# A change to a kernel

A Trainium2 kernel in raw Bass. Each change is traced through the code before it is run; then its result is given, and at the end why.

## The inputs

From the reference program:

~~~python
D_MODEL = 2048
BATCH = 1
SEQ = 256
DEPTH = 1
N_BRANCH = 4
BRANCH_W = 1024
POOL_W = BRANCH_W
POOL_WINDOWS = (2, 4, 8, 16)
POOL_GROUPS = len(POOL_WINDOWS)
POOL_GW = POOL_W // POOL_GROUPS
SGU_W = BRANCH_W
SGU_HEADS = 8
SGU_HD = SGU_W // SGU_HEADS
CHUNK = 128
N_Q_HEADS = 16
N_KV_HEADS = 2
Q_PER_KV = N_Q_HEADS // N_KV_HEADS
HEAD_DIM = 64
ATTN_W = N_Q_HEADS * HEAD_DIM
KV_W = N_KV_HEADS * HEAD_DIM
WINDOW = 128
BLOCK = 128
NUM_BUCKETS = 32
MAX_DISTANCE = 128
CONV_W = BRANCH_W
CONV_K = 31
ALPHA = (2 * DEPTH) ** 0.25
BETA = (8 * DEPTH) ** -0.25
LN_EPS = 1e-5
IN_SPLITS = (POOL_W, POOL_W,
             SGU_W, SGU_W, SGU_W,
             ATTN_W, KV_W, KV_W, ATTN_W,
             2 * CONV_W, CONV_W,
             N_BRANCH * D_MODEL)
D_IN = sum(IN_SPLITS)
SPLIT_POINTS = [int(p) for p in np.cumsum(IN_SPLITS)[:-1]]
GRID_W = 64
CTX_LEN = 256
HEAD_DIM_2 = 128
N_GROUPS = 4
HEADS_PER_GROUP = D_MODEL // (N_GROUPS * HEAD_DIM_2)
Q_BLOCK = 128
def setup_inputs(seed=0):
    out = dict(first_inputs(seed))
    for name, value in second_inputs(seed + 1).items():
        if name != "x":
            out[name + "_2"] = value
    return out
def setup_inputs(seed=0):
    import zlib
    import numpy as np
    out = dict(_drawn_inputs(seed))
    spreads = {}
    factors = {'pool_scale': 6.865,
     'sgu_ln_g': 8.0,
     'sgu_ln_b': 8.0,
     'sgu_b': 5.784,
     'attn_sinks': 8.0,
     'rel_bias': 6.721,
     'conv_b': 8.0,
     'conv_ln_g': 8.0,
     'conv_ln_b': 8.0,
     'g_attn_2': 8.0,
     'g_ffn_2': 4.424,
     'na_rpb_2': 8.0,
     'gqa_gq_2': 8.0,
     'gqa_gk_2': 8.0,
     'mla_gq_2': 8.0,
     'mla_gkv_2': 8.0,
     'diff_lq1_2': 3.697,
     'diff_lk1_2': 3.157,
     'diff_lq2_2': 5.384,
     'diff_lk2_2': 8.0,
     'diff_gsub_2': 8.0,
     'g_final_2': 2.735}
    for name, (base, spread) in spreads.items():
        noise = np.random.default_rng([zlib.crc32(name.encode()), seed]).standard_normal(out[name].shape)
        drawn = base * np.exp(spread * noise) if base else spread * noise
        out[name] = jnp.asarray(drawn.astype(out[name].dtype))
    for name, factor in factors.items():
        out[name] = (out[name] * factor).astype(out[name].dtype)
    return out
~~~

## The kernel

This version passes the check below. Parts that the changes do not touch are left out, as marked.

~~~python
import math
from contextlib import ExitStack
import numpy as np
import concourse.bass as bass
from concourse import mybir
F32 = mybir.dt.float32
F32R = mybir.dt.float32r
ALU = mybir.AluOpType
ACT = mybir.ActivationFunctionType
AX = mybir.AxisListType.X
BASE = 16512
KB = 1024
# ... lines 13 to 21 left out
XT, CT, ALL = (0, 1), (2, 3), (0, 1, 2, 3)
class Marks:
    def __init__(self):
        self.value, self.count, self.seen = {}, {}, set()
    def inc(self, sem, *key, by=1):
        n = self.count.get(id(sem), 0) + by
        self.count[id(sem)] = n
        assert key not in self.seen, key
        self.seen.add(key)
        assert self.value.get(key, (sem, n)) == (sem, n), key
        self.value[key] = (sem, n)
        return sem, by
# ... lines 34 to 43 left out
        self.eng, self.marks, self.dry, self.upto = eng, marks, dry, {}
    def wait_ge(self, *key):
        if self.dry:
            return
        sem, n = self.marks.value[key]
        if self.upto.get(id(sem), 0) < n:
            self.upto[id(sem)] = n
            self.eng.wait_ge(sem, n)
# ... lines 52 to 75 left out
        row, col = (t // 64).astype(np.float32), (t % 64).astype(np.float32)
# ... lines 77 to 84 left out
def flat(ap):
    return ap.rearrange("p a b -> p (a b)")
def f32(ap):
    return ap.bitcast(F32)
class Strip:
    def __init__(self, name, src, kts, ncols, stat, tbs, evac):
        self.name, self.src, self.kts, self.ncols = name, src, kts, ncols
        self.stat, self.tbs, self.evac = stat, tbs, evac
def program(nc, I, out):
    ctx = ExitStack()
    with ctx:
        sems = {}
        def S(name):
            if name not in sems:
                sems[name] = ctx.enter_context(nc.semaphore(name))
            return sems[name]
        def at(name, off, shape, dt=F32):
            assert off % 32 == 0
            return nc.alloc_sbuf_tensor_at(name, shape, dt, offset=BASE + off)
# ... lines 104 to 110 left out
        oFY = o; o += 16 * KB
        oMG = o; o += 16 * KB
        oR1 = o; o += 26 * KB
# ... lines 114 to 123 left out
        sg = at("sg", oSG, [128, 2, 512])
        acc = at("acc", oAC, [128, 2, 512])
        small_at = [oSM]
        def small(name, shape, dt=F32):
            n = 4
            for s in shape[1:]:
                n *= s
            t = at(name, small_at[0], shape, dt)
# ... lines 132 to 138 stand in the diff
        rope_off = small_at[0]
        ropeA = small("ropeA", [128, 2, 2, 128])
# ... lines 141 to 146 left out
        rs = small("rs", [128, 24])
# ... lines 148 to 153 left out
        acx = small("acx", [128, 2, 16])
# ... lines 155 to 158 left out
        scr_x1 = dram("scr_x1", [128, 2, 2048])
# ... lines 160 to 185 left out
        glT = at("glT", oR1 + 8 * KB, [128, 8, 286])
        d_o = at("d_o", oR1, [128, 8, 256])
# ... lines 188 to 200 left out
        x1 = at("x1", oR2, [128, 2, 2048])
        lnr = [at("lnr0", oS1, [128, 2048]), at("lnr1", oSW, [128, 2048])]
        hch = at("hch", oFY, [128, 16, 256], F32R)
# ... lines 204 to 211 stand in the diff
        rt = at("rt", oR1 + 24 * KB, [128, 512])
        pps = [at("pp", oR1 + 20 * KB, [128, 2, 512]), at("ppb", oS1, [128, 2, 512])]
# ... lines 214 to 220 left out
        gq_q = at("gq_q", M1, [128, 2, 4, 128])
# ... lines 222 to 238 left out
        x2 = at("x2", oMG, [128, 2, 2048])
        gta = at("gta", oSW, [128, 2, 512])
        x2p = at("x2p", M0, [128, 2, 2048])
        sqj = at("sqj", oFY + 2 * KB, [128, 2, 512])
        gst = at("gst", oEX, [16, 2, 128])
        fh, fl = at("fh", oFX, [128, 16, 256], F32R), at("fl", oFX + 16 * KB, [128, 16, 256], F32R)
# ... lines 245 to 251 stand in the diff
        gfx = at("gfx", oSG, [128, 2, 512])
        gfy = at("gfy", oFX, [128, 2, 2048])
        col, rows_of, r = {}, [], 0
        for name, src, n in (("c", I["c_2"].rearrange("a (r p) -> (a r) p", p=128), 16),
                             ("cc", I["c_ctx_2"].rearrange("(r p) -> r p", p=128), 16),
                             ("ga", I["g_attn_2"].rearrange("a (r p) -> (a r) p", p=128), 16),
                             ("gf", I["g_ffn_2"].rearrange("a (r p) -> (a r) p", p=128), 16),
                             ("cb", I["conv_b"].rearrange("a (r p) -> (a r) p", p=128), 8),
                             ("sb", I["sgu_b"][0], 8),
# ... lines 261 to 266 left out
        def pcol(name, k=0, n=1):
            return par[:, col[name] + k:col[name] + k + n]
        strips, by_name = [], {}
        def strip(name, src, kts, ncols, stat, tbs, evac, need=(), ktneed=None):
# ... lines 271 to 324 left out
        def win2(name, c0, n, tbs, evac, ktneed=None):
            strip(name, W2[:, c0:c0 + n], range(16), n, st2, tbs, evac, ktneed=ktneed)
        CTN = (("hcT", 1, 7), ("sq1", 1))
        win2("nkc", 512, 512, CT, ("copy", lambda tb: flat(na_k[:, tb, :, :]), CTN), lambda kt, tb: ("hcl", 1, kt // 2))
        win2("nvc", 1024, 512, CT, ("copy", lambda tb: na_v[:, tb, :], ()))
        win2("nq", 0, 512, XT, ("copy", lambda tb: flat(na_q[:, tb, :, :]), (("hxT", 7),)),
# ... lines 331 to 337 stand in the diff
        win2("dfk", 3904, 512, ALL, ("copy", lambda tb: flat(df_k[:, tb, :, :]), (("pv", "gq", 2), ("pv", "gq", 3))))
        win2("dfq", 3392, 512, XT, ("copy", lambda tb: flat(df_q[:, tb, :, :]), ()))
# ... lines 340 to 400 left out
        E = {s.name: s.end for s in strips}
# ... lines 402 to 432 left out
        slots = [(0, 1) if len(rows) == 2 else (p % 2,) for p, (_, rows, _) in enumerate(pieces)]
# ... lines 434 to 445 left out
        B = {}
# ... lines 447 to 456 left out
        B["glT"] = [E["dg1"] + 2 + f // 2 for f in range(8)]
# ... lines 458 to 464 stand in the diff
        B["qk"] = [E["q1"] + 2 + f for f in range(5)]
        B["heads"] = [E["cg1"] + 6 + 10 * g for g in range(4)]
        B["yC"] = [E["bD3"] + 1 + f for f in range(4)]
# ... lines 468 to 474 stand in the diff
        B["gq"] = [E["gkv"] + 10, E["gkv"] + 12, E["gkv"] + 15, E["gkv"] + 17]
# ... lines 476 to 489 left out
        M = Marks()
        bank_of, sum_beat = {}, {}
        def side(*key):
            return banks[bank_of.get(key, 4)]
        def main_ps(s, tb):
            return banks[main_bank[s.name, tb]][:, 0:s.ncols]
        M = Marks()
        bank_of = {}
        def side(*key):
            return banks[bank_of.get(key, 4)]
# ... lines 500 to 527 left out
        def pool(eng, dry):
            W = Waits(eng, M, dry)
            beat = [0]
            def until(b):
                while beat[0] < b:
                    yield
            def power(t, n, *key):
                W.wait_ge("var", *key)
                eng.tensor_tensor(t, t, mhalf[:, 0:n], ALU.pow).then_inc(*M.inc(S("rstd"), "rstd", *key))
# ... lines 537 to 657 left out
            def na_bias():
                for h in range(4):
# ... lines 660 to 666 stand in the diff
                        W.wait_ge("biased", h - 2, 1)
                    for r in range(4):
                        src = bass.AP(tensor=scr_na.tensor, offset=(h * 15 + 7 - r) * 128 + 63,
                                      ap=[[60 * 128 - 1, 64], [128, 4], [1, 64]])
                        eng.dma_start(nab[n][(r % 2) * 64:(r % 2) * 64 + 64, r // 2, :, :], src) \
                            .then_inc(*M.inc(S(f"nab_in{n}"), "nab", h, r, by=16))
# ... lines 673 to 691 left out
                        power(sx[:, 10 + x:11 + x], 1, "df", h, x)
# ... lines 693 to 699 stand in the diff
                    yield from until(B["gT"][r] + 1)
                    W.wait_ge("gst", r)
                    eng.dma_start(scr_gate[r].rearrange("(c p) -> c p", p=128), gst[:, r, :]) \
                        .then_inc(*M.inc(S("gate_out"), "gate", r, by=16))
# ... lines 704 to 739 left out
        def act(eng, dry):
# ... lines 741 to 743 left out
            def until(b):
                while beat[0] < b:
                    yield
            def copy(dst, src):
                return eng.activation(dst, src, ACT.Copy)
# ... lines 749 to 859 left out
            def qk1():
                for k in range(5):
                    yield from until(B["qk"][k] + 1)
                    for i in range(2):
                        f = 2 * k + i
                        W.wait_ge("qkT", f)
                        dst = q_n[:, :, f, :] if f < 8 else kd[:, :, f - 8, :, :].rearrange("p t a b -> p t (a b)")
                        copy(dst, side("qkT", f)[:, 0:256].rearrange("p (t c) -> p t c", t=2)) \
                            .then_inc(*M.inc(S("qk1"), "qk", f))
            def heads1(g):
# ... lines 870 to 874 left out
                for bq in range(2):
                    for hh in range(4):
                        p = pb[:, hh, 0:128] if bq == 0 else pb[:, hh, 128:384]
                        n = 4 * bq + hh
                        eng.activation(p, p, ACT.Exp, bias=sx[:, 1, n:n + 1], scale=1.0,
                                       accum_out=sx[:, 2, n:n + 1]).then_inc(*M.inc(S("exp1"), "exp1", g, bq, hh))
# ... lines 881 to 887 stand in the diff
                            W.wait_ge("pv1", 0, g)
                        elif g >= 2:
                            W.wait_ge("pv1", 1, g - 2)
                        elif u == 0:
                            W.wait_ge("yT", "D", 3)
# ... lines 893 to 909 stand in the diff
                    W.wait_ge("ctn", tb)
                    if tb:
# ... lines 912 to 919 stand in the diff
                for tb in range(2):
                    yield from until(B["x1"] + 3 + 2 * tb)
                    W.wait_ge("x1", tb)
# ... lines 923 to 930 stand in the diff
                    n, r = len(src), src[0].shape[1]
                    W.wait_ge("T", key, i)
                    copy(dst, side("T", key, i)[0:r, 0:n * 128].rearrange("p (t c) -> p t c", t=n)) \
                        .then_inc(*M.inc(S("heads_T"), "Tc", key, i))
            def attend(c, h, b, scale, dst, bias=False):
# ... lines 936 to 939 left out
                for x in range(2):
                    src = pp[:, x, :] if bias else side("lg", c, h, x)[:, :]
# ... lines 942 to 1014 left out
            def ot_high():
                for h in range(8):
                    yield from until(B["ot"][h])
                    W.wait_ge("acc", "dfv", 3)
# ... lines 1019 to 1032 stand in the diff
                    W.wait_ge("rstd", "rms3", tb)
# ... lines 1034 to 1036 left out
            def hidden():
                for s in range(11):
                    for c in range(2):
                        yield from until(E[f"fu{s}"] + 2 + c)
                        W.wait_ge("idT", s, c)
                        if s >= 6:
                            W.wait_ge("acc", "wd03", 1)
# ... lines 1044 to 1092 left out
        def dve(eng, dry):
# ... lines 1094 to 1097 left out
            def until(b):
                while beat[0] < b:
                    yield
# ... lines 1101 to 1129 left out
            def ada_end(p):
                yield from until(sum_beat[p] + 1)
# ... lines 1132 to 1140 stand in the diff
                def ev(ins, step="ev"):
# ... lines 1142 to 1311 left out
            def sgu():
                for k in range(4):
                    tb, hp = k // 2, k % 2
# ... lines 1315 to 1322 left out
            def conv():
# ... lines 1324 to 1326 left out
                eng.memset(glT[:, :, 0:30], 0.0).then_inc(*M.inc(S("conv_zero"), "conv_zero"))
# ... lines 1328 to 1330 left out
                W.wait_ge("glT", 7)
                W.wait_ge("cw")
                for k in range(31):
                    for f in range(8):
# ... lines 1335 to 1350 stand in the diff
                    y = d_y[:, tb, s * 512:(s + 1) * 512]
# ... lines 1352 to 1355 left out
                    W.wait_ge("ev", f"ds{s}", tb)
                    tt(y, y, d_g[:, tb, s * 512:(s + 1) * 512], ALU.mult).then_inc(*M.inc(S("conv_out_dve"), "y_d", k))
            def heads1(g):
# ... lines 1359 to 1388 left out
                ts(sx[:, 1, :], sx[:, 0, :], -1.0, None, ALU.mult).then_inc(*M.inc(S("soft1"), "neg1", g))
# ... lines 1390 to 1392 left out
                W.wait_ge("exp1", g)
# ... lines 1394 to 1400 stand in the diff
                    ob = side("pv1", g)[:, 256 * bq:256 * bq + 256].rearrange("p (h d) -> p h d", h=4)
                    ri = sx[:, 4, 4 * bq:4 * bq + 4].unsqueeze(2).broadcast_to([128, 4, 64])
                    od = pb[:, bq, 0:256].rearrange("p (h d) -> p h d", h=4)
                    tt(od, ob, ri, ALU.mult).then_inc(*M.inc(S("soft1"), "od1", g, bq))
                for bq in range(2):
                    cg = c_g[:, bq, 256 * g:256 * g + 256]
                    W.wait_ge("od1", g, bq)
# ... lines 1408 to 1440 stand in the diff
                    W.wait_ge("mod", row, 3)
                W.wait_ge("exb_free", 4)
                for x in range(2):
                    stt(acx[:, x, :], mod[:, 1 + 2 * x, :], 1.0, pcol("ga", 0, 16), ALU.add, ALU.mult) \
                        .then_inc(*M.inc(S("acx"), "acx", x))
                for tb in range(2):
# ... lines 1447 to 1466 stand in the diff
                    W.wait_ge("stz", 3, tb)
                    eng.bn_aggr(mvz[:, tb, :], flat(stz[:, tb, :, :])).then_inc(*M.inc(S("ln_dve"), "mvz", tb))
# ... lines 1469 to 1472 left out
                for tb in range(2):
                    W.wait_ge("rstd", "ln1", tb)
                    for c in range(2):
# ... lines 1476 to 1478 left out
                        stt(x, x, mvz[:, tb, 0:1], lnr[0][:, cs], ALU.subtract, ALU.mult) \
                            .then_inc(*M.inc(S("x1"), "x1a", tb, c))
                        W.wait_ge("x1a", tb, c)
                        stt(x, x, rs[:, 2 + tb:3 + tb], lnr[1][:, cs], ALU.mult, ALU.add) \
                            .then_inc(*M.inc(S("x1"), "x1c", tb, c))
                    M.value["x1", tb] = M.value["x1c", tb, 1]
                yield from until(B["x1"] + 6)
# ... lines 1486 to 1498 stand in the diff
                s1 = cs[:, 1, 0:hd].unsqueeze(1).broadcast_to([128, g, hd])
# ... lines 1500 to 1681 left out
            def norm2():
                e = E["o3"]
                def power_in(tb):
                    W.wait_ge("sq2", 3, tb)
                    eng.tensor_reduce(rs[:, 16 + tb:17 + tb], smx[:, 0, 0, 4 * tb:4 * tb + 4], AX, ALU.add) \
# ... lines 1687 to 1706 stand in the diff
                    tt(fl[:, 4 * q:4 * q + 4, cs], sg[:, q % 2, :].rearrange("p (k c) -> p k c", k=4),
                       f32(fh[:, 4 * q:4 * q + 4, cs]), ALU.subtract).then_inc(*M.inc(S("hT_dve"), "h2l", tb, q))
# ... lines 1709 to 1711 left out
                for n in range(4):
# ... lines 1713 to 1726 stand in the diff
                            power_in(1)
            def hidden():
                for s in range(11):
                    for c in range(2):
# ... lines 1731 to 1733 left out
                        tt(flat(idl[:, kt:kt + 2, :]), side("idT", s, c)[:, :], f32(flat(idh[:, kt:kt + 2, :])),
                           ALU.subtract).then_inc(*M.inc(S("hidden_lo"), "idl", s, c))
            def final():
                for tb in XT:
# ... lines 1738 to 1743 left out
                    W.wait_ge("rstd", "rms3", tb)
                    W.wait_ge("gx", 2, tb)
                    r = rs[:, 22 + tb:23 + tb]
                    ts(gfy[:, tb, 1024:1536], gfy[:, tb, 1024:1536], r, None, ALU.mult) \
# ... lines 1748 to 1754 stand in the diff
                lo(kp)
# ... lines 1756 to 1788 left out
        def pe(eng, dry):
# ... lines 1790 to 1792 left out
            def until(b):
                while beat[0] < b:
                    yield
            def take(key, freed, last, hold=0):
                b = min(busy, key=lambda b: (busy[b], b))
                assert busy[b] <= beat[0], (key, beat[0], busy)
                busy[b] = max(last, hold)
                if b in owner:
                    W.wait_ge(*owner[b])
                owner[b] = freed
                bank_of[key] = b
                return banks[b]
            def mm(dst, l, r, start=True, stop=True):
                return eng.matmul(dst, l, r, start=start, stop=stop)
            def tr(dst, src):
                n = src.shape[0]
                return eng.transpose(dst, src, ident[0:n, 0:n])
# ... lines 1810 to 1915 left out
            def sgu():
                for j in range(4):
                    tb, hp = j // 2, j % 2
# ... lines 1919 to 1926 left out
            def conv():
                for f in range(8):
                    yield from until(B["glT"][f])
                    ps = take(("glT", f), ("glc", f), B["glT"][f] + 1)
                    W.wait_ge("ev", "dg1", 1)
                    for tb in range(2):
                        ins = tr(ps[:, tb * 128:(tb + 1) * 128], d_n[:, tb, f * 128:(f + 1) * 128])
                    ins.then_inc(*M.inc(S("side"), "glT", f))
                for j in range(4):
# ... lines 1936 to 1942 stand in the diff
            def qk1():
# ... lines 1944 to 1952 left out
            def heads1(g):
                u, b = g % 2, B["heads"][g]
                pb, pt = pbs[u], pts[u]
                for hp in range(2):
                    yield from until(b + hp)
                    for i in range(2):
# ... lines 1959 to 1964 left out
                        mm(ps[:, 128:384], q_n[off:off + 64, 1, fb, :],
# ... lines 1966 to 1982 stand in the diff
                        vk = slice(kv * 64, kv * 64 + 64)
                        o1, o2 = bo[:, hh * 64:hh * 64 + 64], bo[:, 256 + hh * 64:256 + hh * 64 + 64]
                        W.wait_ge("pt1", g, hp, i)
                        mm(o1, pt[:, i, 0:128], vv[:, 0, vk])
# ... lines 1987 to 1993 stand in the diff
                    ps = take((key + "T", *kp_key, kp), (freed, *kp_key, kp), b[kp] + 1)
                    for e in ready:
                        W.wait_ge(*e)
# ... lines 1997 to 2015 stand in the diff
                    yield from until(b + i // 2)
# ... lines 2017 to 2021 left out
                    ins.then_inc(*M.inc(S("side"), "T", key, i))
# ... lines 2023 to 2066 left out
            def diff(h):
# ... lines 2068 to 2084 left out
                bo = take(("dfo", h), ("dfc", h), b + 6)
# ... lines 2086 to 2098 left out
            def gates():
                for r in range(2):
                    row = 6 + r
                    yield from until(B["gT"][r])
                    ps = take(("gT", r), ("gst", r), B["gT"][r] + 1)
                    for n in range(4):
                        W.wait_ge("mod", row, n)
# ... lines 2106 to 2120 stand in the diff
                    for c in range(2):
                        yield from until(E[f"fu{s}"] + 1 + c)
                        ps = take(("idT", s, c), ("idl", s, c), E[f"fu{s}"] + 2 + c)
                        W.wait_ge("ev", f"fu{s}", 1)
# ... lines 2125 to 2130 left out
            chains = [small_start(), mixer(), rows_T(("yT", "A"), B["yA"], a_in, ("yl", "A"), ("grp", 3)), sgu(),
# ... lines 2132 to 2141 stand in the diff
                      *[attend("na", h, B["na"][h], lambda x, h=h: [(na_q[:, x, h, :], na_k[:, :, h, :])],
# ... lines 2143 to 2216 left out
~~~

## The check

Each version is built for the chip and then run in the instruction-level simulator with its race detector on. The run must end, and the outputs must be finite and agree with the reference within bounds. A version can fail by a data race, a semaphore race, a deadlock, NaN or inf, wrong values, a read of memory that it has not written, or a refusal by the build. The simulator fills memory that was never written with NaN and refuses most reads of bytes that still belong to an earlier tile.

## Change 1, to the kernel above

~~~diff
--- before.py
+++ after.py
@@ -132,7 +132,6 @@
             small_at[0] += -(-n // 32) * 32
             return t
         ident = small("ident", [128, 128])
-        ones = small("ones", [128, 128])
         par = small("par", [128, 112])
         mod = small("mod", [128, 8, 16])
         brow = small("brow", [128, 512])
@@ -204,8 +203,6 @@
         hcl = at("hcl", oFY + 16 * KB, [128, 16, 256], F32R)
         ctn = at("ctn", oR1, [128, 2048])
         sqt = at("sqt", oR1 + 8 * KB, [128, 2048])
-        dgc = at("dgc", oR1 + 16 * KB, [128, 128])
-        dgx = at("dgx", oR1, [128, 2, 128])
         hxh, hxl = mh, ml
         ot = at("ot", oSW, [128, 8, 256])
         nab = [at(f"nab{i}", oR2 + (12 + 2 * i) * KB, [128, 2, 4, 64]) for i in range(2)]
@@ -245,7 +242,6 @@
         sil = at("sil", oFY, [128, 2, 512])
         hn = at("hn", oFY + 4 * KB, [128, 2, 512])
         gtf = at("gtf", oFY + 8 * KB, [128, 4, 512])
-        dgf = at("dgf", oFY, [128, 2, 128])
         idh = at("idh", oR1, [128, 24, 256], F32R)
         idl = at("idl", oR1 + 24 * KB, [128, 24, 256], F32R)
         gfin = at("gfin", oS1, [128, 2048])
@@ -331,7 +327,7 @@
              lambda kt, tb: ("hxl", kt // 2))
         win2("nk", 512, 512, XT, ("copy", lambda tb: flat(na_k[:, tb, :, :]), ()))
         win2("nv", 1024, 512, XT, ("copy", lambda tb: na_v[:, tb, :], ()))
-        win2("gq", 1536, 512, XT, ("copy", lambda tb: flat(gq_q[:, tb, :, :]), (("scr_x1",),)))
+        win2("gq", 1536, 512, XT, ("copy", lambda tb: flat(gq_q[:, tb, :, :]), (("scr_x1", 1), ("x1s", 1))))
         win2("gkv", 2048, 512, ALL, ("copy", lambda tb: flat(gq_kv[:, tb, :, :]), ()))
         win2("mlq", 2560, 512, XT, ("copy", lambda tb: ml_q[:, tb, :], (("pv", "na", 2), ("pv", "na", 3))))
         win2("mlc", 3072, 320, ALL, ("copy", lambda tb: ml_c[:, tb, :], ()))
@@ -458,7 +454,7 @@
         B["taps"] = E["dg1"] + 7
         TAPS = 2.25
         B["cb"] = B["taps"] + int(248 / TAPS) + 1
-        B["dy"] = [B["cb"] + 6 + f for f in range(4)]
+        B["dy"] = [B["cb"] + 4 + f for f in range(4)]
         B["ln_d"] = B["dy"][3] + 2
         B["swish"] = [B["ln_d"] + 10 + f for f in range(4)]
         B["yD"] = [B["swish"][3] + 4 + f for f in range(4)]
@@ -468,7 +464,7 @@
         B["mT"] = [E["gC3"] + 1 + f // 2 for f in range(6)] + [E["bC3"] + 2, E["bC3"] + 3]
         B["hc"] = [E["bC3"] + 6, E["bC3"] + 18]
         B["x1"] = E["wo3"] + 1
-        B["hx"] = [E["wo3"] + 10 + k for k in range(8)]
+        B["hx"] = [E["wo3"] + 11 + k for k in range(8)]
         B["naT"] = E["nq"] + 4, E["nk"] + 3
         B["na"] = [E["nv"] + 3 + 3 * h for h in range(4)]
         B["gqT"] = E["gq"] + 5, E["gkv"] + 8
@@ -660,7 +656,7 @@
                     yield from until(B["na"][h] - 4 if h < 2 else B["na"][h - 2] + 2)
                     n = h % 2
                     if h < 2:
-                        W.wait_ge("scr_x1")
+                        W.wait_ge("scr_x1", 1)
                         W.wait_ge("hxT", 7)
                         W.wait_ge("scr_na", 1)
                     else:
@@ -693,7 +689,7 @@
             def out2():
                 yield from until(E["o0"])
                 W.wait_ge("pv", "ml", 3)
-                W.wait_ge("scr_x1")
+                W.wait_ge("scr_x1", 1)
                 eng.dma_start(x2[:, :, :], scr_x1).then_inc(*M.inc(S("x2_in"), "x2", by=16))
             def gates():
                 for r in range(2):
@@ -881,7 +877,7 @@
                 W.wait_ge("sink1", g)
                 eng.activation(sx[:, 3, :], sx[:, 3, :], ACT.Exp).then_inc(*M.inc(S("exp1"), "exp1", g))
                 for hp in range(2):
-                    yield from until(b + 5 + hp)
+                    yield from until(b + 6 + hp)
                     for i in range(2):
                         W.wait_ge("pT1", g, hp, i)
                         if hp:
@@ -893,17 +889,29 @@
                         else:
                             W.wait_ge("sgu", 3)
                         copy(pt[:, i, :], side("pT1", g, hp, i)[:, 0:384]).then_inc(*M.inc(S("pT1"), "pt1", g, hp, i))
-            def hT_high(key, b, hi_, w, *free):
+            def affine(dst, src, key, kt, Ac, Bc):
+                n = src.shape[1] // 4 if key[0] == "h2t" else src.shape[1] // 2
+                for k in range(src.shape[1] // n):
+                    ins = eng.activation(dst[:, k * n:(k + 1) * n], src[:, k * n:(k + 1) * n], ACT.Identity,
+                                         bias=Bc[:, kt + k:kt + k + 1], scale=Ac[:, kt + k:kt + k + 1])
+                ins.then_inc(*M.inc(S("hT_aff"), *key))
+            def hT_high(key, b, Ac, Bc, hi_, w, *free):
+                c0, n = w[1], w[2]
                 for kp in range(8):
                     yield from until(b[kp] + 1)
                     if kp == 0:
                         for k in free:
                             W.wait_ge(*k)
-                    g = kp % 2
+                    else:
+                        W.wait_ge(key + "h", *w[0], kp - 1)
+                    if kp >= 2:
+                        W.wait_ge(key + "l", *w[0], kp - 2)
+                    g = sg[:, kp % 2, 0:2 * n]
+                    W.wait_ge(key + "T", *w[0], kp)
+                    affine(g, side(key + "T", *w[0], kp)[:, 0:2 * n], (key + "t", *w[0], kp), 2 * kp, Ac, Bc)
                     W.wait_ge(key + "t", *w[0], kp)
-                    c0, n = w[1], w[2]
-                    copy(hi_[:, 2 * kp:2 * kp + 2, c0:c0 + n],
-                         sg[:, g, 0:2 * n].rearrange("p (k c) -> p k c", k=2)).then_inc(*M.inc(S("hT_hi"), key + "h", *w[0], kp))
+                    copy(hi_[:, 2 * kp:2 * kp + 2, c0:c0 + n], g.rearrange("p (k c) -> p k c", k=2)) \
+                        .then_inc(*M.inc(S("hT_hi"), key + "h", *w[0], kp))
             def context():
                 for tb in range(2):
                     yield from until(B["hc"][tb])
@@ -912,8 +920,14 @@
                         W.wait_ge("var", "hc", 0)
                     eng.activation(sqt[:, :], ctn[:, :], ACT.Square, accum_out=rs[:, 1:2]) \
                         .then_inc(*M.inc(S("squares"), "csq", tb))
-                    yield from hT_high("hc", [B["hc"][tb] + 4 + k for k in range(8)], hch, ((tb,), tb * 128, 128),
-                                       ("mT", 7), ("acc", "bC3", 1))
+                    yield from until(B["hc"][tb] + 2)
+                    W.wait_ge("rstd", "hc", tb)
+                    W.wait_ge("csq", tb)
+                    eng.activation(ctn[:, :], ctn[:, :], ACT.Copy, scale=rs[:, 2:3]).then_inc(*M.inc(S("scaled"), "ctns", tb))
+                    yield from hT_high("hc", [B["hc"][tb] + 4 + k for k in range(8)], acx[:, 1, :], mod[:, 2, :], hch,
+                                       ((tb,), tb * 128, 128), ("mT", 7), ("acc", "bC3", 1), ("acx", 1),
+                                       ("ev", "bC3", 0), ("ev", "bC3", 1),
+                                       *((("hcl", 0, 6), ("hcl", 0, 7)) if tb else ()))
             def norm1():
                 yield from until(B["x1"])
                 yield from until(B["x1"] + 2)
@@ -923,8 +937,16 @@
                     W.wait_ge(*(("sq1", 0) if tb else ("csq", 1)))
                     eng.activation(sqt[:, :], x1[:, tb, :], ACT.Square, accum_out=rs[:, 4 + tb:5 + tb]) \
                         .then_inc(*M.inc(S("squares"), "sq1", tb))
-                eng.dma_start(scr_x1, x1[:, :, :]).then_inc(*M.inc(S("scr_x1"), "scr_x1", by=16))
-                yield from hT_high("hx", B["hx"], hxh, ((), 0, 256), ("acc", "wo3", 1))
+                    eng.dma_start(scr_x1[:, tb, :], x1[:, tb, :]).then_inc(*M.inc(S(f"scr_x1{tb}"), "scr_x1", tb, by=16))
+                for tb in range(2):
+                    yield from until(B["x1"] + 7 + 2 * tb)
+                    W.wait_ge("rstd", "rms1", tb)
+                    W.wait_ge("sq1", tb)
+                    W.wait_ge("scr_x1", tb)
+                    eng.activation(x1[:, tb, :], x1[:, tb, :], ACT.Copy, scale=rs[:, 6 + tb:7 + tb]) \
+                        .then_inc(*M.inc(S("scaled"), "x1s", tb))
+                yield from hT_high("hx", B["hx"], acx[:, 0, :], mod[:, 0, :], hxh, ((), 0, 256), ("acc", "wo3", 1),
+                                   ("acx", 0), ("hcl", 1, 6), ("hcl", 1, 7))
             def in_place(key, b, blocks):
                 for i, (src, dst) in enumerate(blocks):
                     yield from until(b + 1 + i // 2)
@@ -1019,14 +1041,39 @@
                     W.wait_ge("o", "na" if h < 4 else "gq", h % 4)
                     copy(oh[:, h, :], ot[:, h, :]).then_inc(*M.inc(S("oT_hi"), "oTh", h))
             def norm2():
-                for tb in XT:
-                    for q in range(4):
-                        yield from until(B["h2"][tb] + 1 + q // 2)
-                        W.wait_ge("acc", "o3", 1)
-                        W.wait_ge("h2t", tb, q)
-                        copy(fh[:, 4 * q:4 * q + 4, tb * 128:(tb + 1) * 128],
-                             sg[:, q % 2, :].rearrange("p (k c) -> p k c", k=4)) \
-                            .then_inc(*M.inc(S("hT_hi"), "h2h", tb, q))
+                e = E["o3"]
+                def scale(tb):
+                    W.wait_ge("rstd", "rms2", tb)
+                    W.wait_ge("ev0", "o3", tb)
+                    for n in range(4):
+                        ks = slice(n * 512, n * 512 + 512)
+                        eng.activation(x2p[:, tb, ks], x2[:, tb, ks], ACT.Copy, scale=rs[:, 18 + tb:19 + tb]) \
+                            .then_inc(*M.inc(S("scaled"), "x2s", tb, n))
+                def quarter(tb, q):
+                    g = sg[:, q % 2, :]
+                    W.wait_ge("acf")
+                    W.wait_ge("ev", "o3", int((tb, q) > (0, 0)))
+                    if (tb, q) >= (0, 2):
+                        W.wait_ge("h2l", *divmod(4 * tb + q - 2, 4))
+                    W.wait_ge("h2T", tb, q)
+                    affine(g, side("h2T", tb, q)[:, :], ("h2t", tb, q), 4 * q, acx[:, 0, :], mod[:, 4, :])
+                    W.wait_ge("acc", "o3", 1)
+                    W.wait_ge("h2t", tb, q)
+                    copy(fh[:, 4 * q:4 * q + 4, tb * 128:(tb + 1) * 128], g.rearrange("p (k c) -> p k c", k=4)) \
+                        .then_inc(*M.inc(S("hT_hi"), "h2h", tb, q))
+                yield from until(e)
+                scale(0)
+                quarter(0, 0)
+                quarter(0, 1)
+                yield from until(e + 1)
+                quarter(0, 2)
+                quarter(0, 3)
+                yield from until(e + 2)
+                scale(1)
+                for h in range(2):
+                    yield from until(e + 3 + h)
+                    quarter(1, 2 * h)
+                    quarter(1, 2 * h + 1)
             def final():
                 for tb in XT:
                     yield from until(closed["wd13", tb] + 1)
@@ -1132,9 +1179,10 @@
                 _, rows, n = pieces[p]
                 W.wait_ge("ada_sum", p)
                 for m, row in enumerate(rows):
-                    eng.tensor_copy(mod[:, row, 4 * n:4 * n + 4], side("ada_sum", p)[:, 4 * m:4 * m + 4]) \
+                    eng.tensor_reduce(mod[:, row, 4 * n:4 * n + 4],
+                                      side("ada_sum", p, m)[:, :].rearrange("p (q t) -> p q t", q=4), AX, ALU.add) \
                         .then_inc(*M.inc(S("mod"), "mod", row, n))
-                M.value["mods", p] = M.value["mod", rows[-1], n]
+                    M.value["mods", p, m] = M.value["mod", row, n]
             def evacuate(s, tb):
                 kind, n, ps = s.evac[0], s.ncols, main_ps(s, tb)
                 g = sg[:, tb % 2, 0:n]
@@ -1335,16 +1383,12 @@
                         yield from until(B["taps"] + int((8 * k + f) / TAPS))
                         w, d = cw[:, f, k:k + 1], d_o[:, f, :]
                         if k == 0:
-                            ins = ts(d, glT[:, f, k:k + 256], w, None, ALU.mult)
+                            ins = ts(d, glT[:, f, k:k + 256], w, pcol("cb", f), ALU.mult, ALU.add)
                         else:
                             W.wait_ge("tap", k - 1, f)
                             ins = stt(d, glT[:, f, k:k + 256], w, d, ALU.mult, ALU.add)
                         ins.then_inc(*M.inc(S("conv_taps"), "tap", k, f))
                 M.value["taps",] = M.value["tap", 30, 7]
-                yield from until(B["cb"])
-                for f in range(8):
-                    W.wait_ge("tap", 30, f)
-                    ts(d_o[:, f, :], d_o[:, f, :], pcol("cb", f), None, ALU.add).then_inc(*M.inc(S("conv_taps"), "cb", f))
                 for k in range(4):
                     yield from until(B["swish"][k] + 1)
                     tb, s = k // 2, k % 2
@@ -1394,7 +1438,7 @@
                 tt(sx[:, 2, :], sx[:, 2, :], sx[:, 3, :], ALU.add).then_inc(*M.inc(S("soft1"), "sum1", g))
                 W.wait_ge("sum1", g)
                 eng.reciprocal(sx[:, 4, :], sx[:, 2, :]).then_inc(*M.inc(S("soft1"), "rec1", g))
-                yield from until(b + 7)
+                yield from until(b + 9)
                 W.wait_ge("rec1", g)
                 W.wait_ge("pv1", 1, g)
                 for bq in range(2):
@@ -1408,33 +1452,16 @@
                     W.wait_ge("ev", "cg1", 1)
                     ins = tt(cg, cg, pb[:, bq, 0:256], ALU.mult)
                 ins.then_inc(*M.inc(S("soft1"), "out1", g))
-            def hT(key, b, Ac, Bc, hi_, lo_, w, *free):
-                for kp in range(9):
-                    if kp < 8:
-                        yield from until(b[kp] + 1)
-                        if kp == 0:
-                            for e in free:
-                                W.wait_ge(*e)
-                        if kp >= 2:
-                            W.wait_ge(key + "l", *w[0], kp - 2)
-                        W.wait_ge(key + "T", *w[0], kp)
-                        n = w[2]
-                        for k in range(2):
-                            kt = 2 * kp + k
-                            ins = ts(sg[:, kp % 2, k * n:(k + 1) * n], side(key + "T", *w[0], kp)[:, k * n:(k + 1) * n],
-                                     Ac[:, kt:kt + 1], Bc[:, kt:kt + 1], ALU.mult, ALU.add)
-                        ins.then_inc(*M.inc(S("hT_dve"), key + "t", *w[0], kp))
-                    if kp:
-                        q = kp - 1
-                        W.wait_ge(key + "h", *w[0], q)
-                        c0, n = w[1], w[2]
-                        tt(lo_[:, 2 * q:2 * q + 2, c0:c0 + n], sg[:, q % 2, 0:2 * n].rearrange("p (k c) -> p k c", k=2),
-                           f32(hi_[:, 2 * q:2 * q + 2, c0:c0 + n]), ALU.subtract) \
-                            .then_inc(*M.inc(S("hT_dve"), key + "l", *w[0], q))
+            def hT_low(key, b, hi_, lo_, w):
+                c0, n = w[1], w[2]
+                for kp in range(8):
+                    yield from until(b[kp] + 2)
+                    W.wait_ge(key + "h", *w[0], kp)
+                    tt(lo_[:, 2 * kp:2 * kp + 2, c0:c0 + n], sg[:, kp % 2, 0:2 * n].rearrange("p (k c) -> p k c", k=2),
+                       f32(hi_[:, 2 * kp:2 * kp + 2, c0:c0 + n]), ALU.subtract) \
+                        .then_inc(*M.inc(S("hT_dve"), key + "l", *w[0], kp))
             def variance(src, n, div, eps, dst, *key):
                 ts(dst, src, 1.0 / div, eps, ALU.mult, ALU.add).then_inc(*M.inc(S("var"), "var", *key))
-            def diagonal(dst, r, *key):
-                ts(dst, ident[:, :], r, None, ALU.mult).then_inc(*M.inc(S("diag"), "diag", *key))
             def context():
                 yield from until(B["hc"][0])
                 for row in range(4):
@@ -1447,20 +1474,9 @@
                     yield from until(B["hc"][tb])
                     W.wait_ge("csq", tb)
                     if tb:
-                        W.wait_ge("diag", "hc", 0)
+                        W.wait_ge("ctns", 0)
                     variance(rs[:, 1:2], 1, 2048, EPS_RMS, rs[:, 2:3], "hc", tb)
-                    yield from until(B["hc"][tb] + 1)
-                    W.wait_ge("rstd", "hc", tb)
-                    if tb:
-                        W.wait_ge("hcT", 0, 7)
-                    else:
-                        W.wait_ge("out1", 3)
-                        W.wait_ge("pT1", 3, 1, 1)
-                        W.wait_ge("pT1", 2, 1, 1)
-                    diagonal(dgc[:, :], rs[:, 2:3], "hc", tb)
-                    yield from hT("hc", [B["hc"][tb] + 4 + k for k in range(8)], acx[:, 1, :], mod[:, 2, :], hch, hcl,
-                                  ((tb,), tb * 128, 128), ("acx", 1), ("ev", "bC3", 0), ("ev", "bC3", 1),
-                                  *((("hcl", 0, 7),) if tb else ()))
+                    yield from hT_low("hc", [B["hc"][tb] + 4 + k for k in range(8)], hch, hcl, ((tb,), tb * 128, 128))
             def norm1():
                 yield from until(B["x1"])
                 for tb in range(2):
@@ -1486,13 +1502,7 @@
                 for tb in range(2):
                     W.wait_ge("sq1", tb)
                     variance(rs[:, 4 + tb:5 + tb], 1, 2048, EPS_RMS, rs[:, 6 + tb:7 + tb], "rms1", tb)
-                yield from until(B["x1"] + 7)
-                W.wait_ge("hcT", 1, 7)
-                for tb in range(2):
-                    W.wait_ge("rstd", "rms1", tb)
-                    diagonal(dgx[:, tb, :], rs[:, 6 + tb:7 + tb], "rms1", tb)
-                yield from hT("hx", B["hx"], acx[:, 0, :], mod[:, 0, :], hxh, hxl,
-                              ((), 0, 256), ("hcl", 1, 7), ("hcl", 1, 6))
+                yield from hT_low("hx", B["hx"], hxh, hxl, ((), 0, 256))
             def rope(x, cs, d, key, *ready):
                 g, hd = x.shape[1], d // 2
                 tmp = rt[:, 0:g * d].rearrange("p (g d) -> p g d", g=g)
@@ -1687,20 +1697,6 @@
                         .then_inc(*M.inc(S("norm_dve"), "sum2", tb))
                     W.wait_ge("sum2", tb)
                     variance(rs[:, 16 + tb:17 + tb], 1, 2048, EPS_RMS, rs[:, 18 + tb:19 + tb], "rms2", tb)
-                def diag(tb):
-                    W.wait_ge("rstd", "rms2", tb)
-                    diagonal(dgf[:, tb, :], rs[:, 18 + tb:19 + tb], "rms2", tb)
-                def quarter(tb, q):
-                    W.wait_ge("acf")
-                    W.wait_ge("ev", "o3", 1)
-                    if (tb, q) >= (0, 2):
-                        W.wait_ge("h2l", *divmod(4 * tb + q - 2, 4))
-                    W.wait_ge("h2T", tb, q)
-                    for k in range(4):
-                        kt, ks = 4 * q + k, slice(k * 128, (k + 1) * 128)
-                        ins = ts(sg[:, q % 2, ks], side("h2T", tb, q)[:, ks], acx[:, 0, kt:kt + 1], mod[:, 4, kt:kt + 1],
-                                 ALU.mult, ALU.add)
-                    ins.then_inc(*M.inc(S("hT_dve"), "h2t", tb, q))
                 def low_quarter(tb, q):
                     cs = slice(tb * 128, (tb + 1) * 128)
                     W.wait_ge("h2h", tb, q)
@@ -1713,14 +1709,9 @@
                     W.wait_ge("mod", 4, n)
                     W.wait_ge("mod", 5, n)
                 stt(acx[:, 0, :], mod[:, 5, :], 1.0, pcol("gf", 0, 16), ALU.add, ALU.mult).then_inc(*M.inc(S("acx"), "acf"))
-                diag(0)
                 for tb in XT:
                     for h in range(2):
                         yield from until(B["h2"][tb] + 1 + h)
-                        if (tb, h) == (0, 1):
-                            diag(1)
-                        quarter(tb, 2 * h)
-                        quarter(tb, 2 * h + 1)
                         low_quarter(tb, 2 * h)
                         low_quarter(tb, 2 * h + 1)
                         if (tb, h) == (0, 0):
@@ -1748,7 +1739,6 @@
                         .then_inc(*M.inc(S("result"), "scaled3", tb))
                     stt(gfy[:, tb, 1536:2048], x2[:, tb, 1536:2048], r, gfin[:, 1536:2048], ALU.mult, ALU.mult) \
                         .then_inc(*M.inc(S("result"), "result", tb, 1))
-            eng.memset(ones[:, :], 1.0).then_inc(*M.inc(S("ones"), "ones"))
             eng.memset(mhalf[:, :], -0.5).then_inc(*M.inc(S("ones"), "half"))
             for kp in range(4):
                 xT(kp)
@@ -1936,7 +1926,7 @@
                     tb, fp = j // 2, j % 2
                     yield from until(B["dy"][j])
                     ps = take(("dyT", j), ("dyc", j), B["dy"][j] + 1)
-                    W.wait_ge("cb", 7)
+                    W.wait_ge("taps")
                     for f in range(4):
                         ins = tr(ps[:, f * 128:(f + 1) * 128], d_o[:, 4 * fp + f, tb * 128:(tb + 1) * 128])
                     ins.then_inc(*M.inc(S("side"), "dyT", j))
@@ -1966,17 +1956,17 @@
                            kd[off:off + 64, :, kv, :, :].rearrange("p t a b -> p t (a b)")) \
                             .then_inc(*M.inc(S("side"), "lg1", g, hp, i))
                 for hp in range(2):
-                    yield from until(b + 4 + hp)
+                    yield from until(b + 5 + hp)
                     W.wait_ge("exp1", g)
                     for i in range(2):
-                        ps = take(("pT1", g, hp, i), ("pt1", g, hp, i), b + 5 + hp)
+                        ps = take(("pT1", g, hp, i), ("pt1", g, hp, i), b + 6 + 2 * hp)
                         for c in range(3):
                             ins = tr(ps[:, c * 128:(c + 1) * 128], pb[:, 2 * hp + i, c * 128:(c + 1) * 128])
                         ins.then_inc(*M.inc(S("side"), "pT1", g, hp, i))
                 for hp in range(2):
-                    yield from until(b + 5 + hp)
+                    yield from until(b + 7 + hp)
                     if hp == 0:
-                        bo = take(("pv1", g), ("od1", g, 1), b + 7)
+                        bo = take(("pv1", g), ("od1", g, 1), b + 9)
                     for i in range(2):
                         hh = 2 * hp + i
                         kv = (4 * g + hh) // 8
@@ -1987,7 +1977,7 @@
                         mm(o2, pt[:, i, 128:256], vv[:, 0, vk], True, False)
                         ins = mm(o2, pt[:, i, 256:384], vv[:, 1, vk], False, True)
                     ins.then_inc(*M.inc(S("side"), "pv1", hp, g))
-            def scaled_T(key, b, kp_key, freed, src, dg, tbs, *ready):
+            def scaled_T(key, b, kp_key, freed, src, tbs, *ready):
                 nb = len(tbs)
                 for kp in range(8):
                     yield from until(b[kp])
@@ -1997,19 +1987,17 @@
                     for k in range(2):
                         for x, tb in enumerate(tbs):
                             kt = 2 * kp + k
-                            ins = mm(ps[:, (nb * k + x) * 128:(nb * k + x + 1) * 128], src(tb)[:, kt * 128:(kt + 1) * 128],
-                                     dg(tb))
+                            ins = tr(ps[:, (nb * k + x) * 128:(nb * k + x + 1) * 128], src(tb)[:, kt * 128:(kt + 1) * 128])
                     ins.then_inc(*M.inc(S("side"), key + "T", *kp_key, kp))
             def h2_T():
                 for tb in XT:
                     yield from until(B["h2"][tb])
                     for q in range(4):
                         ps = take(("h2T", tb, q), ("h2t", tb, q), B["h2"][tb] + 1 + q // 2)
-                        W.wait_ge("diag", "rms2", tb)
-                        W.wait_ge("ev", "o3", tb)
+                        W.wait_ge("x2s", tb, q)
                         for k in range(4):
                             kt = 4 * q + k
-                            ins = mm(ps[:, k * 128:(k + 1) * 128], x2[:, tb, kt * 128:(kt + 1) * 128], dgf[:, tb, :])
+                            ins = tr(ps[:, k * 128:(k + 1) * 128], x2p[:, tb, kt * 128:(kt + 1) * 128])
                         ins.then_inc(*M.inc(S("side"), "h2T", tb, q))
             def in_place(key, b, blocks, *ready):
                 for i, src in enumerate(blocks):
@@ -2106,15 +2094,15 @@
                     tr(ps[0:16, 0:128], mod[:, row, :]).then_inc(*M.inc(S("side"), "gT", r))
             def ada_sum(p):
                 yield from until(ada_beat[p] + 4)
-                while min(busy.values()) > beat[0]:
+                two = len(slots[p])
+                while sorted(busy.values())[two - 1] > beat[0]:
                     yield
-                two = len(slots[p])
                 sum_beat[p] = beat[0]
-                ps = take(("ada_sum", p), ("mods", p), beat[0] + 1)
                 W.wait_ge("ada", p, 15, two - 1)
                 for m in range(two):
+                    ps = take(("ada_sum", p, m), ("mods", p, m), beat[0] + 1)
                     for q in range(4):
-                        ins = mm(ps[:, 4 * m + q:4 * m + q + 1], acc[:, slots[p][m], q * 128:(q + 1) * 128], ones[:, 0:1])
+                        ins = tr(ps[:, q * 128:(q + 1) * 128], acc[:, slots[p][m], q * 128:(q + 1) * 128])
                 ins.then_inc(*M.inc(S("side"), "ada_sum", p))
             def hidden():
                 for s in range(11):
@@ -2132,10 +2120,9 @@
                       rows_T(("yT", "B"), B["yB"], u_n, ("yl", "B"), ("sgu_out", 3)), conv(),
                       rows_T(("yT", "D"), B["yD"], d_y, ("yl", "D"), ("y_d", 3)), qk1(), *[heads1(g) for g in range(4)],
                       rows_T(("yT", "C"), B["yC"], c_g, ("yl", "C"), ("out1", 3), ("out1", 2)), merged_T(),
-                      *[scaled_T("hc", [B["hc"][tb] + 4 + k for k in range(8)], (tb,), "hct", lambda t: ctn,
-                                 lambda t: dgc[:, :], (0,), ("diag", "hc", tb), ("ctn", tb)) for tb in range(2)],
-                      scaled_T("hx", B["hx"], (), "hxt", lambda tb: x1[:, tb, :],
-                               lambda tb: dgx[:, tb, :], XT, ("diag", "rms1", 1), ("x1", 1)),
+                      *[scaled_T("hc", [B["hc"][tb] + 4 + k for k in range(8)], (tb,), "hct", lambda t: ctn, (0,),
+                                 ("ctns", tb)) for tb in range(2)],
+                      scaled_T("hx", B["hx"], (), "hxt", lambda tb: x1[:, tb, :], XT, ("x1s", 1)),
                       in_place("naq", B["naT"][0], [[na_q[:, tb, h, :] for tb in XT] for h in range(4)], ("ea", "nq", 1)),
                       in_place("nak", B["naT"][1], [[na_k[:, tb, h, :] for tb in ALL] for h in range(4)],
                                ("ea", "nk", 1), ("ea", "nkc", 3)),
~~~

### Trace

1. Hunk list.
- `ones`, `dgc`, `dgx`, `dgf` go; the small area shrinks by 512 bytes.
- The `gq` evacuation waits `("scr_x1", 1), ("x1s", 1)`. Beats `dy` and `hx` move, and the pool waits become `("scr_x1", 1)`.
- Heads: `pt1` copy, `pT1`, `pv1` and `od1` move later.
- ACT gains `affine`, in-place scaling of `ctn` and `x1`, two stores of `x1`, and scaling of `x2` into `x2p`.
- DVE loses the affine and the diagonals and keeps `hT_low`. `mod` comes from `tensor_reduce`. Conv bias folds into tap 0.
- PE replaces matmuls by diagonals or ones with `tr`; `ada_sum` takes one bank per row.

2. `ada_sum`. For a two-row piece, `two` is 2 and `sorted(busy.values())[1] > beat[0]` holds until two banks are free. The first `take` sets its bank to beat+1; the second finds the other, so the assertion in `take` holds. Each bank gets four [128,128] transposes, 2 KiB in all. Element [j, q*128+t] is acc[t, q*128+j], so the reduction over t gives [128,4], the column sum wanted. One increment, after both rows, serves `W.wait_ge("ada_sum", p)`; PE matmuls complete in program order, so row 0 is covered. Owners `("mods", p, m)` are set beside each `mod` increment, and one PSUM input to VectorE is legal. With `ones` gone, its memset went too, and no printed line still names it.

3. Conv. `ts(d, glT..., w, pcol("cb", f), ALU.mult, ALU.add)` has two [128,1] pointer scalars, both F32, so they have the same dtype, as the VectorE page requires. Is `par` written before tap 0? The lines that fill it are left out, and this read is earlier than the old one. It still follows `glT` 7, which is deep in the branch work. PE now waits `"taps"`, the value of `tap` 30, 7. That is the last increment of `conv_taps`, so it covers all eight `f`. The bias is added once, in k=0.

4. Heads. For g, PE transposes hp 0 at b+5 (banks to b+6) and hp 1 at b+6 (banks to b+8), with `bo` b+7 to b+9. Could a ring of waits arise? ACT copies hp 0 at b+6, and for g>=2 needs `("pv1", 1, g-2)`, issued at b(g-2)+8, which is b(g)-12. ACT copies hp 1 at b+7 and needs `pv1` 0, issued by PE at b+7 behind only `pt1` 0. PE at b+8 needs `pt1` 1. Each wait points to earlier work. At b+7 heads hold three banks, no more than the old b+5 peak of two old, two new and `bo`, with a last beat now allowed to be reused.

5. Context, tb=0. ACT squares `ctn` (`csq` 0), DVE forms rs[2], Pool powers it, and ACT waits `("rstd","hc",0)` and scales `ctn` in place. PE waits `("ctns", 0)`. tb=1: the `csq` write of rs[1] waits `var` 0, as printed. DVE's rewrite of rs[2] waits `("ctns", 0)`, its last reader. The tb=1 load of `ctn` is in left-out lines; its natural guard, `hcT`, still follows every access to the first copy.

6. `sg` now gets written by ACT, where DVE wrote it before. Is the DVE evacuation ordered against that? tb=0 waits `("ev","bC3",0)` and 1. kp=0 writes half 0, kp=1 half 1, and kp=2 waits `hcl` 0. kp=7 waits `hcl` 5. tb=1 waits `hcl` 0,6 and 0,7. `hx` waits `hcl` 1,6 and 1,7, and its `x1s` path follows the LN work on DVE. If a `wo` evacuation wrote `sg` between, the old ACT copy would have been hit as well; that evacuation's lines are left out.

7. `affine` shapes. hc: 256 columns, n=128, two trips. hx: 512 columns, n=256, matching PE's `(nb * k + x) * 128`. h2: n=128, four trips. Scale and bias are [128,1] columns at kt+k, so `func(scale*in+bias)` gives the old product and sum. Who orders `acx` and `mod`? `("acx", 1)`, `("acx", 0)` and `acf`; DVE waits on the mod rows before those. Names `hct`, `hxt`, `h2t` match the owners that PE passes.

8. Removed waits. `out1` 3 and the two `pT1` waits guarded the write of `dgc` at oR1+16K; that write is gone. `("hcT",1,7)` guarded `dgx` over `ctn`, also gone. `hcl` over `oMG` is reached only after `hch`, whose ACT writer waits `mT` 7 and `acc`.

9. `x1`. ACT waits `x1` tb, squares, and starts `scr_x1[:, tb, :]` on its own semaphore. In-place scaling waits `("scr_x1", tb)`, so the DMA has read before the write. Does `out2`, waiting only for half 1, see half 0 land? `x1s` 0 waited for half 0 on ACT; `x1s` 1 is later on that FIFO engine, and PE waits `("x1s",1)`; Pool waits `hxT` 7 and `pv`. Closed by that chain. `nab` at oR2+12K lies in half 1, and it waits `hxT` 7, the last PE read. `gq_q` has both waits.
PE transposes hx from wo3+11 to wo3+18, lows to wo3+20. `nq` comes after `nkc` and `nvc`, sixteen k tiles each, so its `hxl` waits look to be issued after; the beat lengths are left out.

10. norm2. ACT: scale(0), quarters (0,0), (0,1); e+1 (0,2), (0,3); e+2 scale(1); e+3, e+4 the rest. scale(1) needs DVE's `power_in(1)`, which stands after `low_quarter(0,1)`; that needs `h2h` 0,1, issued by ACT before. No ring there. Quarter (0,2) waits `h2l` 0,0, and (1,0) waits `h2l` 0,2, issued by DVE at (0,1).
Does `scale(0)` read finished `x2`? `rms2` rests on `sq2` 3, which read the last quarter. `("ev0","o3",tb)` is a key in left-out lines, though `def ev(ins, step="ev")` shows that other step names exist. Where ACT issues `sq2` is left out too; if it came behind norm2 it would block.
`x2p` at M0: is it free? Its old users are attention data, all upstream of o3's result; other uses of `x2p` are left out. PE waits `("x2s", tb, q)`, and columns q*512 to q*512+511 match n=q. `x2` itself stays unscaled for the final residual.

11. `sg` in norm2: (0,0) uses half 0 and waits `ev` o3 0; (0,1) half 1, `ev` 1. Later halves wait `h2l` two quarters back. All transposes are fp32 into fp32 PSUM, legal for TensorE.

12. Weighing. No printed line opens a race or a wrong value. The riskiest new access is ACT's in-place write of `x1` beside the DMA that saves it, closed by `W.wait_ge("scr_x1", tb)`; next is `x2p` over M0, closed through `("rstd","rms2",tb)`. Residual doubt sits in the left-out order of `sq2` and in `ev0`, where a deadlock would be the fault met first. The forecast is a pass.

Verdict before the run: it passes the check (chance of passing: 77 in 100).

### Result

The version passed the check.

## Why change 1 passed

A near version read memory that it had not written, or went out of bounds:

~~~text
RuntimeError: Attempt to read data for sbuf tensor hcl_119 (id: 76) accessed memory that's potentially conflicting with
  - x1s_122 (line 103, 
~~~

From that version to this one (the hunks that bear on the fault; 4 others are left out):

~~~diff
--- before.py
+++ after.py
@@ -204,5 +204,4 @@
         ctn = at("ctn", oR1, [128, 2048])
         sqt = at("sqt", oR1 + 8 * KB, [128, 2048])
-        x1s = at("x1s", oMG, [128, 2, 2048])
         hxh, hxl = mh, ml
         ot = at("ot", oSW, [128, 8, 256])
@@ -939,10 +938,11 @@
                     eng.activation(sqt[:, :], x1[:, tb, :], ACT.Square, accum_out=rs[:, 4 + tb:5 + tb]) \
                         .then_inc(*M.inc(S("squares"), "sq1", tb))
-                eng.dma_start(scr_x1, x1[:, :, :]).then_inc(*M.inc(S("scr_x1"), "scr_x1", by=16))
+                    eng.dma_start(scr_x1[:, tb, :], x1[:, tb, :]).then_inc(*M.inc(S(f"scr_x1{tb}"), "scr_x1", tb, by=16))
                 for tb in range(2):
-                    yield from until(B["x1"] + 7 + tb)
+                    yield from until(B["x1"] + 7 + 2 * tb)
                     W.wait_ge("rstd", "rms1", tb)
-                    W.wait_ge("mT", 7)
-                    eng.activation(x1s[:, tb, :], x1[:, tb, :], ACT.Copy, scale=rs[:, 6 + tb:7 + tb]) \
+                    W.wait_ge("sq1", tb)
+                    W.wait_ge("scr_x1", tb)
+                    eng.activation(x1[:, tb, :], x1[:, tb, :], ACT.Copy, scale=rs[:, 6 + tb:7 + tb]) \
                         .then_inc(*M.inc(S("scaled"), "x1s", tb))
                 yield from hT_high("hx", B["hx"], acx[:, 0, :], mod[:, 0, :], hxh, ((), 0, 256), ("acc", "wo3", 1),
@@ -2123,5 +2123,5 @@
                       *[scaled_T("hc", [B["hc"][tb] + 4 + k for k in range(8)], (tb,), "hct", lambda t: ctn, (0,),
                                  ("ctns", tb)) for tb in range(2)],
-                      scaled_T("hx", B["hx"], (), "hxt", lambda tb: x1s[:, tb, :], XT, ("x1s", 1)),
+                      scaled_T("hx", B["hx"], (), "hxt", lambda tb: x1[:, tb, :], XT, ("x1s", 1)),
                       in_place("naq", B["naT"][0], [[na_q[:, tb, h, :] for tb in XT] for h in range(4)], ("ea", "nq", 1)),
                       in_place("nak", B["naT"][1], [[na_k[:, tb, h, :] for tb in ALL] for h in range(4)],
~~~

The weak place is where the scaled x1 goes before the PE transposes. This version scales in place: `eng.activation(x1[:, tb, :], x1[:, tb, :], ACT.Copy, ...)`. The unscaled rows must first reach `scr_x1`, because `out2` loads `x2` from there. `W.wait_ge("scr_x1", tb)` holds the overwrite until that half's DMA has landed, `W.wait_ge("sq1", tb)` until the square has read it, and PE transposes only after `("x1s", 1)`.

The near version used a separate buffer, `x1s = at("x1s", oMG, [128, 2, 2048])`. The code gives `oFY = o; o += 16 * KB` and then `oMG = o`, so `oFY + 16 * KB`, where `hcl` starts, is `oMG`. Both tensors fill 16 KiB per partition, so they are the same bytes. Before writing `x1s` the near norm1 waited for its `rstd` and for `("mT", 7)`, and for no reader of `hcl`, while `hcl` was still needed: `nkc` waits `("hcl", 1, kt // 2)`. The message names a read of `hcl` that conflicts with `x1s`. The reading instruction is not named; likely it is a W2 context matmul. The deciding rule, that bytes now holding another tensor may not be read, comes from the check and the message; the overlap comes from the code.

On a chip. No chip run of this version is shown, and a pass in the simulator leaves that open.

The trace in hindsight. The forecast was right. Step 9 decided it: both halves are stored before being scaled, and the readers are chained behind. False in step 4: "with a last beat now allowed to be reused". `take` is unchanged and already accepted `busy[b] <= beat[0]`, so the old hp 0 banks (last beat b+5) were reusable at b+5. Heads therefore need three banks at the old b+5 and three at the new b+7.

The result settles, for the simulator, the doubts of steps 3, 5, 6, 9 and 10: `par`, the second `ctn` load, the `sg` users, the issue of `nq`, and `sq2`, `ev0` and M0. Those closings rested on left-out lines. The trace did not weigh `oMG` as an alternative target.

To carry over. When scaling moves into a copy before a transpose, add up the destination's offset to see which live tensor holds those bytes and who still reads it. If it is done in place, check that the unscaled copy has landed and every earlier reader has finished first.
